# A change to a kernel

A Trainium2 kernel in Tile for eight cores. Each change is traced through the code before it is run; then its result is given, and at the end why.

## The inputs

From the reference program:

~~~python
D_MODEL = 2048
BATCH = 1
SEQ = 256
DEPTH = 1
HEAD_DIM = 128
ATTN_Q_HEADS = 16
ATTN_KV_HEADS = 4
ATTN_GROUP = ATTN_Q_HEADS // ATTN_KV_HEADS
IDX_HEADS = 16
IDX_DIM = 64
TOPK_MAX = 256
Q_BLOCK = 128
RET_HEADS = 8
RET_QK_DIM = 128
RET_V_DIM = 256
RET_CHUNK = 128
ROPE_BASE = 10000.0
D_FF = 4 * D_MODEL
EPS = 1e-6
ATTN_W = ATTN_Q_HEADS * HEAD_DIM
KV_W = ATTN_KV_HEADS * HEAD_DIM
IDX_Q_W = IDX_HEADS * IDX_DIM
RET_QK_W = RET_HEADS * RET_QK_DIM
RET_V_W = RET_HEADS * RET_V_DIM
IN_SPLITS = (ATTN_W, KV_W, KV_W, IDX_Q_W, IDX_DIM, IDX_HEADS,
             RET_QK_W, RET_QK_W, RET_V_W, RET_V_W, D_MODEL, D_MODEL)
D_IN = ATTN_W + 2 * KV_W + IDX_Q_W + IDX_DIM + IDX_HEADS + 2 * RET_QK_W + 2 * RET_V_W + 2 * D_MODEL
kernel_name = "hybrid_dsa_retention_gated_block"
_drawn_inputs = setup_float32
def setup_float32(seed: int = 0) -> dict:
    key = jax.random.key(0)
    ks = jax.random.split(key, 14)
    def w(k, shape, fan_in):
        return jax.random.normal(k, shape, jnp.float32) * fan_in ** -0.5
    def gain(k, shape):
        return 1.0 + 0.02 * jax.random.normal(k, shape, jnp.float32)
    return {
        "x": jax.random.normal(ks[0], (BATCH, SEQ, D_MODEL), jnp.float32),
        "ln1_g": gain(ks[1], (DEPTH, D_MODEL)),
        "w_in": w(ks[2], (DEPTH, D_MODEL, D_IN), D_MODEL),
        "q_norm_g": gain(ks[3], (DEPTH, HEAD_DIM)),
        "k_norm_g": gain(ks[4], (DEPTH, HEAD_DIM)),
        "ret_gn_g": gain(ks[5], (DEPTH, RET_V_W)),
        "ret_gn_b": 0.02 * jax.random.normal(ks[6], (DEPTH, RET_V_W), jnp.float32),
        "w_up_attn": w(ks[7], (DEPTH, ATTN_W, D_MODEL), ATTN_W),
        "w_up_ret": w(ks[8], (DEPTH, RET_V_W, D_MODEL), RET_V_W),
        "w_out": w(ks[9], (DEPTH, D_MODEL, D_MODEL), D_MODEL),
        "ln2_g": gain(ks[10], (DEPTH, D_MODEL)),
        "w_ff1": w(ks[11], (DEPTH, D_MODEL, D_FF), D_MODEL),
        "w_ff2": w(ks[12], (DEPTH, D_FF, D_MODEL), D_FF),
    }
def setup_float32(seed=0):
    import zlib
    import numpy as np
    out = dict(_drawn_inputs(seed))
    spreads = {}
    factors = {'ln1_g': 2.672,
     'q_norm_g': 8.0,
     'k_norm_g': 8.0,
     'ret_gn_g': 8.0,
     'ret_gn_b': 8.0,
     'ln2_g': 9.87}
    for name, (base, spread) in spreads.items():
        noise = np.random.default_rng([zlib.crc32(name.encode()), seed]).standard_normal(out[name].shape)
        drawn = base * np.exp(spread * noise) if base else spread * noise
        out[name] = __import__('jax').numpy.asarray(drawn.astype(out[name].dtype))
    for name, factor in factors.items():
        out[name] = (out[name] * factor).astype(out[name].dtype)
    return out
def setup_inputs():
    return {k: jnp.asarray(v).astype(jnp.bfloat16) for k, v in setup_float32(0).items()}
~~~

## The kernel

This version passes the check below.

~~~python
import numpy as np
from concourse import bass, mybir
BF = mybir.dt.bfloat16
F32 = mybir.dt.float32
ACTF = mybir.ActivationFunctionType
ALU = mybir.AluOpType
AX = mybir.AxisListType
G8 = [list(range(8))]
D = 2048
EPS = 1e-6
NEG = -1e30
O_AQ, O_AK, O_AV, O_IQ, O_IK, O_IW = 0, 2048, 2560, 3072, 4096, 4160
O_RQ, O_RK, O_RV, O_RG, O_GA, O_GB = 4176, 5200, 6224, 8272, 10320, 12368
SCALE = 128 ** -0.5
def input_shard_spec():
    return {}
def _tables():
    pos = np.arange(256, dtype=np.float64)
    inv = 10000.0 ** (-np.arange(0, 128, 2, dtype=np.float64) / 128)
    ang = pos[:, None] * inv[None]
    cs = np.stack([np.cos(ang), np.sin(ang)], 1)
    rot = np.zeros((8, 256, 2, 2, 64), np.float32)
    for h in range(8):
        lg = np.log(1.0 - 2.0 ** (-5.0 - h))
        gq = np.exp(lg * pos)
        gk = np.exp(-lg * pos) * SCALE
        rot[h, :, :, 0] = cs * gq[:, None, None]
        rot[h, :, :, 1] = cs * gk[:, None, None]
    ca = np.zeros((8, 32, 256), np.float32)
    for c in range(8):
        for t in range(2):
            for i in range(16):
                ca[c, t * 16 + i] = np.where(np.arange(256) <= t * 128 + 16 * c + i, 0.0, NEG)
    par = np.zeros((8, 128, 2), np.float32)
    par[0::2, :, 0] = 1.0
    par[1::2, :, 1] = 1.0
    return rot, ca, par
def kernel(tc, ins, outs):
    nc = tc.nc
    V, S, P, T, Y = nc.vector, nc.scalar, nc.gpsimd, nc.tensor, nc.sync
    rot_np, ca_np, par_np = _tables()
    rot_d = nc.inline_tensor(rot_np, name="rot_tab")
    par_d = nc.inline_tensor(par_np, name="par_tab")
    ca_d = nc.inline_tensor(ca_np, name="ca_tab")
    pid = nc.partition_id()
    c256 = pid * 256
    c128 = pid * 128
    kvo = O_AK + (pid % 2) * 512 + (pid // 2) * 128
    x_d = ins["x"][0]
    xv = x_d.rearrange("(t p) d -> p t d", p=128)
    w_in = ins["w_in"][0].rearrange("(k p) n -> p k n", p=128)
    w_ua = ins["w_up_attn"][0].rearrange("(k p) n -> p k n", p=128)
    w_ur = ins["w_up_ret"][0].rearrange("(k p) n -> p k n", p=128)
    w_o = ins["w_out"][0].rearrange("(k p) n -> p k n", p=128)
    w_1 = ins["w_ff1"][0].rearrange("(k p) n -> p k n", p=128)
    w_2 = ins["w_ff2"][0].rearrange("(k p) n -> p k n", p=128)
    out_d = outs[0][0]
    ds = bass.ds
    SYNC = mybir.DependencyInfo(mybir.DependencyClass.Sync, mybir.DependencyReason.DATA)
    hist = []
    def load(out, in_, slow=False, window=2.4, after=None):
        rows = 1
        for d in out.shape[:-1]:
            rows *= d
        run = out.shape[-1] * 2
        cost = rows * run / 333e3 * (2 if run < 512 else 1) + 0.02
        i = Y.dma_start(out, in_, allow_slow_non_contiguous=slow)
        if after is not None:
            tc.add_manual_dep(i.ins, after.ins.name, SYNC, reason="urgent exchange first")
        acc = 0.0
        for j in range(len(hist) - 1, -1, -1):
            if acc >= window:
                tc.add_manual_dep(i.ins, hist[j][0].ins.name, SYNC, reason="bounded loads in flight")
                break
            acc += hist[j][1]
        hist.append((i, cost))
    def ts(out, in0, s1, s2, op0, op1):
        return V.tensor_scalar(out, in0, s1, s2, op0, op1)
    def mul(out, in0, s1):
        return V.tensor_scalar(out, in0, s1, 0.0, ALU.mult, ALU.add)
    with (
        tc.sbuf_pool(name="cst", bufs=1) as cp,
        tc.sbuf_pool(name="agb", bufs=1) as ap,
        tc.sbuf_pool(name="wk", bufs=2) as wk,
        tc.sbuf_pool(name="wgt", bufs=1) as wp,
        tc.psum_pool(name="pm", bufs=4) as pm,
        tc.psum_pool(name="pt", bufs=2) as pt,
        tc.psum_pool(name="pa", bufs=2) as pa,
        tc.manual_schedule(engines={mybir.EngineType.PE, mybir.EngineType.SP, mybir.EngineType.Activation, mybir.EngineType.DVE, mybir.EngineType.Pool}),
    ):
        g1r = cp.tile([16, 128], BF, name="g1r")
        S.dma_start(g1r[:], ins["ln1_g"][0].rearrange("(k p) -> k p", p=128))
        e_b = ap.tile([128, 2, 256], BF, name="e_b")
        e_r = ap.tile([128, 8, 2, 256], BF, name="e_r", tag="e_ro")
        e_a = ap.tile([128, 8, 2, 256], BF, name="e_a")
        e_m = [ap.tile([128, 8, 2, 128], BF, name=f"e_m{h}") for h in range(2)]
        e_x = [ap.tile([128, 8, 2, 128], BF, name=f"e_x{h}") for h in range(2)]
        e_s = ap.tile([128, 8, 2], F32, name="e_s")
        e_sc = ap.tile([128, 512], F32, name="e_sc")
        sc = ap.tile([128, 2, 256], F32, name="sc")
        cc_cm = tc.collective(
            replica_groups=G8,
            shared_outs=[e_sc[:], e_b[:], e_r[:], e_a[:], e_x[0][:]],
            sems=5)
        cc = cc_cm.__enter__()
        sem_i = [0]
        def send(dst, src, **kw):
            sm_ = cc.sems[sem_i[0]]
            sem_i[0] += 1
            n = cc.remote_dma_broadcast_einops(dst, src, remote_sem=sm_, **kw)
            cc.wait_inc(sm_, n, acquire=[dst])
        idb = cp.tile([128, 128], BF, name="idb")
        P.memset(idb[:], 0.0)
        P.affine_select(out=idb[:], in_=idb[:], compare_op=ALU.not_equal, fill=1.0, base=0, pattern=[[-1, 128]], channel_multiplier=1)
        ones = cp.tile([128, 128], F32, name="ones")
        V.memset(ones[:], 1.0)
        idf = cp.tile([128, 128], F32, name="idf")
        V.tensor_copy(idf[:], idb[:])
        m3 = cp.tile([128, 384], F32, name="m3")
        V.memset(m3[:], 1.0)
        for o in (0, 256):
            P.affine_select(out=m3[:, o:o + 128], in_=m3[:, o:o + 128], compare_op=ALU.is_ge, fill=0.0, base=0, pattern=[[1, 128]], channel_multiplier=-1)
        sel = cp.tile([128, 2, 32], F32, name="sel")
        V.memset(sel[:], 0.0)
        for t in range(2):
            V.reduce_sum(sel[:, t, t * 16:t * 16 + 16], idf[:].rearrange("p (r i) -> p i r", i=16), axis=AX.X)
        onesb = cp.tile([128, 1], BF, name="onesb")
        V.memset(onesb[:], 1.0)
        mh = cp.tile([128, 3], F32, name="mh")
        V.memset(mh[:], -0.5)
        V.memset(sc[:, 0, 128:256], 0.0)
        warm = cp.tile([128, 1], F32, name="warm")
        S.activation(warm[:], mh[:, 0:1], ACTF.Tanh)
        xt = wp.tile([128, 2, D], BF, name="xt", tag="sE")
        for q in range(4):
            load(xt[:, :, q * 512:(q + 1) * 512], xv[:, :, q * 512:(q + 1) * 512])
        wi = wp.tile([128, 16, 208], BF, name="wi")
        for j in range(4):
            ks = slice(j * 4, j * 4 + 4)
            load(wi[:, ks, 0:128], w_in[:, ks, ds(O_IQ + c128, 128)])
            load(wi[:, ks, 128:208], w_in[:, ks, O_IK:O_IK + 80])
        wa = wp.tile([128, 16, 384], BF, name="wa", tag="sB")
        qkg = cp.tile([128, 2, 128], BF, name="qkg")
        gn = cp.tile([128, 2, 256], BF, name="gn")
        par = cp.tile([128, 2], F32, name="par")
        for j in range(4):
            ks = slice(j * 4, j * 4 + 4)
            load(wa[:, ks, 0:256], w_in[:, ks, ds(O_AQ + c256, 256)])
            load(wa[:, ks, 256:384], w_in[:, ks, ds(kvo, 128)])
        load(par[:], par_d[ds(pid, 1)].rearrange("o p s -> p (o s)"))
        for j in range(2):
            load(qkg[:, j], ins["q_norm_g" if j == 0 else "k_norm_g"][0].partition_broadcast(128))
            load(gn[:, j], ins["ret_gn_g" if j == 0 else "ret_gn_b"][0][ds(c256, 256)].partition_broadcast(128))
        ca = cp.tile([32, 256], F32, name="ca")
        load(ca[:], ca_d[ds(pid, 1)].rearrange("o p s -> (o p) s"))
        wr = wp.tile([128, 16, 512], BF, name="wr", tag="sA")
        rot = cp.tile([128, 2, 2, 2, 64], F32, name="rot", tag="c4")
        for j in range(2):
            ks = slice(j * 8, j * 8 + 8)
            load(wr[:, ks, 0:128], w_in[:, ks, ds(O_RQ + c128, 128)])
            load(wr[:, ks, 128:256], w_in[:, ks, ds(O_RK + c128, 128)])
            load(wr[:, ks, 256:512], w_in[:, ks, ds(O_RV + c256, 256)])
            load(rot[:, j], rot_d[ds(pid, 1), j * 128:(j + 1) * 128].rearrange("o p a b d -> p (o a) b d"))
        wg = wp.tile([128, 16, 256], BF, name="wg", tag="sD")
        for j in range(2):
            load(wg[:, j * 8:(j + 1) * 8], w_in[:, j * 8:(j + 1) * 8, ds(O_RG + c256, 256)])
        wab = wp.tile([128, 16, 2, 256], BF, name="wab", tag="sC")
        def load_wab(g, j, after=None):
            ks = slice(j * 8, j * 8 + 8)
            load(wab[:, ks, g], w_in[:, ks, ds((O_GA, O_GB)[g] + c256, 256)], after=after)
        for g, j in ((0, 0), (0, 1), (1, 0)):
            load_wab(g, j)
        xo = cp.tile([128, 2, 256], BF, name="xo", tag="c1a")
        load(xo[:], x_d[:, ds(c256, 256)].rearrange("(t p) d -> p t d", p=128))
        g2t = cp.tile([128, 2], BF, name="g2t")
        load(g2t[:], ins["ln2_g"][0][ds(c256, 256)].rearrange("(k p) -> p k", p=128), slow=True)
        g1f = cp.tile([128, 16], F32, name="g1f")
        hhl = wp.tile([128, 2, 16, 256], BF, name="hhl", tag="sH")
        hh, hl = hhl[:, 0], hhl[:, 1]
        ptg = pa.tile([128, 16], BF, name="ptg", tag="pa")
        T.transpose(ptg[:], g1r[:], idb[0:16, 0:16])
        V.tensor_copy(g1f[:], ptg[:])
        ptxs = [pt.tile([128, 4, 256], BF, name="ptx", tag="pt") for _ in range(2)] + [pa.tile([128, 4, 256], BF, name="ptx", tag="pa") for _ in range(2)]
        for kq, ptx in enumerate(ptxs):
            for k4 in range(4):
                k = kq * 4 + k4
                for t in range(2):
                    T.transpose(ptx[:, k4, t * 128:(t + 1) * 128], xt[:, t, k * 128:(k + 1) * 128], idb[:])
            for k4 in range(4):
                k = kq * 4 + k4
                S.activation(hh[:, k], ptx[:, k4], ACTF.Copy, scale=g1f[:, k:k + 1])
            for k4 in range(4):
                k = kq * 4 + k4
                V.scalar_tensor_tensor(hl[:, k], ptx[:, k4], g1f[:, k:k + 1], hh[:, k], ALU.mult, ALU.subtract)
        class Proj:
            def __init__(self, w, n, lo=False):
                self.ps = [pm.tile([128, 512], F32, name="ps", tag="pm") for _ in range(2)]
                self.w, self.n = w, n
                self.todo = []
                if lo:
                    for j in range(4):
                        self.todo += [(hh, k) for k in range(j * 4, j * 4 + 4)] + [(hl, k) for k in range(j * 4, j * 4 + 4)]
                else:
                    self.todo = [(hh, k) for k in range(16)]
                self.i = 0
            def run(self, cnt):
                for _ in range(cnt):
                    src, k = self.todo[self.i]
                    for t in range(2):
                        T.matmul(self.ps[t][:, 0:self.n], src[:, k, t * 128:(t + 1) * 128], self.w[:, k, 0:self.n],
                                 start=(self.i == 0), stop=(self.i == len(self.todo) - 1))
                    self.i += 1
        ms = cp.tile([128, 2, 2], F32, name="ms")
        for t in range(2):
            for j in range(2):
                junk = wk.tile([128, 1024], BF, name="junk", tag="junk", bufs=1)
                S.activation(junk[:], xt[:, t, j * 1024:(j + 1) * 1024], ACTF.Square, scale=float(D) ** -0.5, accum_out=ms[:, t, j:j + 1])
        mse = cp.tile([128, 2], F32, name="mse")
        V.scalar_tensor_tensor(mse[:], ms[:, :, 0], EPS, ms[:, :, 1], ALU.add, ALU.add)
        r = cp.tile([128, 2], F32, name="r")
        P.tensor_tensor(r[:], mse[:], mh[:, 0:2], ALU.pow)
        rh = cp.tile([128, 2], F32, name="rh")
        mul(rh[:], r[:], 0.5)
        rr = cp.tile([128, 2], F32, name="rr")
        V.tensor_tensor(rr[:], r[:], r[:], ALU.mult)
        g1 = Proj(wi, 208, lo=True)
        g1.run(32)
        psi = g1.ps
        iqk = cp.tile([128, 2, 256], F32, name="iqk", tag="c2a")
        iwt = cp.tile([128, 2, 2], F32, name="iwt")
        for t in range(2):
            S.activation(iqk[:, t, 0:128], psi[t][:, 0:128], ACTF.Copy)
            V.tensor_copy(iwt[:, t], psi[t][:, ds(192 + pid * 2, 2)])
        for t in range(2):
            mul(iqk[:, 1 - t, 192:256], psi[1 - t][:, 128:192], r[:, 1 - t:2 - t])
            S.activation(iqk[:, t, 128:192], psi[t][:, 128:192], ACTF.Copy, scale=r[:, t:t + 1])
        g4 = Proj(wa, 384)
        g4.run(2)
        iqT = cp.tile([128, 256], F32, name="iqT", tag="c1b")
        ikT = cp.tile([128, 256], F32, name="ikT")
        pti = [pt.tile([128, 256], F32, name="pti", tag="pt") for _ in range(2)]
        for q in range(2):
            for t in range(2):
                T.transpose(pti[q][:, t * 128:(t + 1) * 128], iqk[:, t, q * 128:(q + 1) * 128], idf[:])
        S.activation(iqT[:], pti[0][:], ACTF.Copy)
        V.tensor_copy(ikT[:], pti[1][:])
        g4.run(3)
        for t in range(2):
            n = 128 * (t + 1)
            if t == 1:
                g4.run(1)
            for h in range(2):
                pl = pa.tile([128, 512], F32, name="pl", tag="pa")
                T.matmul(pl[:, 0:n], iqT[h * 64:(h + 1) * 64, t * 128:(t + 1) * 128], ikT[h * 64:(h + 1) * 64, 0:n], start=True, stop=True)
                if h == 0:
                    ts(sc[:, t, 0:n], pl[:, 0:n], 0.0, iwt[:, t, 0:1], ALU.max, ALU.mult)
                else:
                    tmp = wk.tile([128, 256], F32, name="stmp", tag="f256", bufs=6)
                    ts(tmp[:, 0:n], pl[:, 0:n], 0.0, iwt[:, t, 1:2], ALU.max, ALU.mult)
                    V.tensor_tensor(sc[:, t, 0:n], sc[:, t, 0:n], tmp[:, 0:n], ALU.add)
        send(e_sc[:], sc[:].rearrange("p t f -> p (t f)"), rearrange="R (S i) f -> S (R i) f")
        g4.run(7)
        rbc = cp.tile([128, 256], F32, name="rbc", tag="c1b")
        prb = pa.tile([128, 512], F32, name="prb", tag="pa")
        for t in range(2):
            dg = wk.tile([128, 128], F32, name="dg", tag="dg")
            mul(dg[:], idf[:], rh[:, t:t + 1])
            T.matmul(prb[:, t * 128:(t + 1) * 128], ones[:], dg[:], start=True, stop=True)
        V.tensor_copy(rbc[:], prb[:, 0:256])
        psw = pa.tile([32, 256], F32, name="psw", tag="pa")
        for t in range(2):
            T.matmul(psw[:], sel[:, t], e_sc[:, t * 256:(t + 1) * 256], start=(t == 0), stop=(t == 1))
        work = cp.tile([32, 256], F32, name="work", tag="c1c")
        bsel = cp.tile([32, 256], BF, name="bsel")
        V.tensor_tensor(work[:], psw[:], ca[:], ALU.add)
        m8 = cp.tile([32, 8], F32, name="m8")
        def topk(n):
            for _ in range(n):
                V.max(m8[:], work[:])
                V.match_replace(work[:], m8[:], work[:], -3e38)
        ts(qkg[:, 1], qkg[:, 1], par[:, 0:1], par[:, 1:2], ALU.mult, ALU.add)
        topk(4)
        g4.run(3)
        psa = g4.ps
        aqk = cp.tile([128, 2, 2, 128], BF, name="aqk")
        kvp = cp.tile([128, 2, 128], BF, name="kvp")
        s3 = cp.tile([128, 2, 3], F32, name="s3")
        rn = cp.tile([128, 2, 3], F32, name="rn")
        for t in range(2):
            sq = wk.tile([128, 3, 128], BF, name="sq", tag="sq", bufs=1)
            for h in range(3):
                S.activation(sq[:, h], psa[t][:, h * 128:(h + 1) * 128], ACTF.Square, scale=128 ** -0.5, accum_out=s3[:, t, h:h + 1])
            ts(rn[:, t], s3[:, t], rr[:, t:t + 1], EPS, ALU.mult, ALU.add)
            P.tensor_tensor(rn[:, t], rn[:, t], mh[:], ALU.pow)
        topk(2)
        for t in range(2):
            ts(rn[:, t, 2:3], rn[:, t, 2:3], par[:, 0:1], par[:, 1:2], ALU.mult, ALU.add)
            mul(rn[:, t], rn[:, t], r[:, t:t + 1])
            V.scalar_tensor_tensor(kvp[:, t], psa[t][:, 256:384], rn[:, t, 2:3], qkg[:, 1], ALU.mult, ALU.mult)
        send(e_x[0][:], kvp[:], repeat="R p t d -> S p R t d")
        for t in range(2):
            for h in range(2):
                V.scalar_tensor_tensor(aqk[:, t, h], psa[t][:, h * 128:(h + 1) * 128], rn[:, t, h:h + 1], qkg[:, 0], ALU.mult, ALU.mult)
        topk(2)
        bt = wk.tile([32, 256], F32, name="bt", tag="f256", bufs=6)
        ts(bt[:], work[:], -2e38, NEG, ALU.is_gt, ALU.mult)
        hold_b = V.tensor_tensor(bsel[:], bt[:], ca[:], ALU.add)
        send(e_b[:], bsel[:], repeat="R (t i) f -> S (R i) t f", sizes={"t": 2})
        load_wab(1, 1, hold_b)
        wur = wp.tile([128, 16, 256], BF, name="wur", tag="sU")
        wua = wp.tile([128, 16, 256], BF, name="wua", tag="sV")
        wo = wp.tile([128, 16, 256], BF, name="wo")
        def load_sq(w, d, after):
            for j in range(2):
                ks = slice(j * 8, j * 8 + 8)
                load(w[:, ks], d[:, ks, ds(c256, 256)], after=after)
        load_sq(wua, w_ua, hold_b)
        load_sq(wur, w_ur, hold_b)
        load_sq(wo, w_o, hold_b)
        g2 = Proj(wr, 512)
        g2.run(13)
        aT = cp.tile([128, 3, 256], BF, name="aT")
        pta = pt.tile([128, 4, 128], BF, name="pta", tag="pt")
        for h in range(2):
            for t in range(2):
                T.transpose(pta[:, h * 2 + t], aqk[:, t, h], idb[:])
        S.activation(aT[:, 0:2], pta[:].rearrange("p (h t) d -> p h (t d)", h=2), ACTF.Copy)
        pr = cp.tile([128, 2, 2, 256], BF, name="pr", tag="c2b")
        pe = wk.tile([128, 2, 2, 256], BF, name="pe", tag="junk", bufs=1)
        def score(t):
            n = 128 * (t + 1)
            pss = pa.tile([128, 2, 256], F32, name="pss", tag="pa")
            for h in range(2):
                T.matmul(pss[:, h, 0:n], aT[:, h, t * 128:(t + 1) * 128], aT[:, 2, 0:n], start=True, stop=False)
                T.matmul(pss[:, h, 0:n], idb[:], e_b[:, t, 0:n], start=False, stop=True)
            mx = wk.tile([128, 2], F32, name="mx", tag="mx")
            V.reduce_max(mx[:], pss[:, :, 0:n], axis=AX.X)
            nm = wk.tile([128, 2], F32, name="nm", tag="nm")
            mul(nm[:], mx[:], -SCALE)
            ls = wk.tile([128, 2], F32, name="ls", tag="ls")
            for h in range(2):
                S.activation(pe[:, t, h, 0:n], pss[:, h, 0:n], ACTF.Exp, bias=nm[:, h:h + 1], scale=SCALE, accum_out=ls[:, h:h + 1])
            return ls
        def normal(t, ls):
            n = 128 * (t + 1)
            rl = wk.tile([128, 2], F32, name="rl", tag="rl")
            V.reciprocal(rl[:], ls[:])
            for h in range(2):
                mul(pr[:, h, t, 0:n], pe[:, t, h, 0:n], rl[:, h:h + 1])
        g2.run(3)
        psr = g2.ps
        rqk = cp.tile([128, 2, 2, 2, 64], BF, name="rqk")
        rv = cp.tile([128, 2, 256], BF, name="rv")
        def rotary(t):
            xin = psr[t][:, 0:256].rearrange("p (q h d) -> p q h d", q=2, h=2)
            t1 = wk.tile([128, 2, 2, 64], F32, name="rt1", tag="f256", bufs=6)
            t2 = wk.tile([128, 2, 2, 64], F32, name="rt2", tag="f256", bufs=6)
            for h in range(2):
                V.scalar_tensor_tensor(t1[:, :, h], xin[:, :, h], r[:, t:t + 1], rot[:, t, 0], ALU.mult, ALU.mult)
                V.scalar_tensor_tensor(t2[:, :, h], xin[:, :, h], r[:, t:t + 1], rot[:, t, 1], ALU.mult, ALU.mult)
            V.tensor_tensor(rqk[:, t, :, 0], t1[:, :, 0], t2[:, :, 1], ALU.subtract)
            V.tensor_tensor(rqk[:, t, :, 1], t1[:, :, 1], t2[:, :, 0], ALU.add)
        rotary(0)
        for t in range(2):
            S.activation(rv[:, t], psr[t][:, 256:512], ACTF.Copy, scale=r[:, t:t + 1])
        kv = cp.tile([128, 2, 2, 128], BF, name="kv")
        S.activation(kv[:], e_x[0][:, ds((pid // 2) * 2, 2)], ACTF.Copy)
        av = kv[:, 1]
        g3 = Proj(wg, 256)
        g3.run(4)
        ptk = pt.tile([128, 256], BF, name="ptk", tag="pt")
        for t in range(2):
            T.transpose(ptk[:, t * 128:(t + 1) * 128], kv[:, 0, t], idb[:])
        S.activation(aT[:, 2], ptk[:], ACTF.Copy)
        g3.run(3)
        ls0 = score(0)
        ls1 = score(1)
        rotary(1)
        normal(0, ls0)
        normal(1, ls1)
        ug = cp.tile([128, 2, 2, 256], F32, name="ug", tag="c4")
        class Gate:
            def __init__(self, g, ct):
                self.g, self.ct, self.k = g, ct, 0
            def run(self, cnt):
                g, ct = self.g, self.ct
                if self.k == 0:
                    self.pg = pm.tile([128, 256], F32, name="pg", tag="pm")
                for _ in range(cnt):
                    k = self.k
                    T.matmul(self.pg[:], wab[:, k, g, ct * 128:(ct + 1) * 128], hh[:, k], start=(k == 0), stop=(k == 15))
                    self.k += 1
            def done(self):
                self.run(16 - self.k)
                tg = wk.tile([128, 256], F32, name="tg", tag="f256", bufs=6)
                V.tensor_tensor(tg[:], self.pg[:], rbc[:], ALU.mult)
                S.activation(ug[:, self.g, self.ct], tg[:], ACTF.Tanh)
        w1 = [wp.tile([128, 16, 512], BF, name=f"w1_{j}", tag="s" + "BA"[j]) for j in range(2)]
        def load_w1(j, qs, after=None):
            for q in qs:
                ks = slice(q * 4, q * 4 + 4)
                load(w1[j][:, ks], w_1[:, ks, ds(pid * 1024 + j * 512, 512)], after=after)
        load_w1(0, range(1))
        w2 = [None] * 4
        def load_w2(j, after, qs=(0, 1)):
            if w2[j] is None:
                w2[j] = wp.tile([128, 16, 256], BF, name=f"w2_{j}", tag="s" + "DEUV"[j])
            for q in qs:
                ks = slice(q * 8, q * 8 + 8)
                load(w2[j][:, ks], w_2[:, j * 16 + q * 8:j * 16 + q * 8 + 8, ds(c256, 256)], after=after)
        pTt = cp.tile([128, 2, 3, 128], BF, name="pTt")
        oaT = cp.tile([128, 2, 256], BF, name="oaT")
        ga0, ga1, gb0, gb1 = [Gate(g, ct) for g in range(2) for ct in range(2)]
        g3.run(9)
        us = []
        for t in range(2):
            u = wk.tile([128, 256], F32, name="u", tag="f256", bufs=6)
            S.activation(u[:], g3.ps[t][:, 0:256], ACTF.Tanh, scale=rh[:, t:t + 1])
            us.append(u)
        ga0.run(4)
        ptr = pt.tile([128, 4, 128], BF, name="ptr", tag="pt")
        for q in range(2):
            for t in range(2):
                T.transpose(ptr[:, q * 2 + t], rqk[:, t, q].rearrange("p h d -> p (h d)"), idb[:])
        rT = cp.tile([128, 2, 256], BF, name="rT")
        S.activation(rT[:], ptr[:].rearrange("p (q t) d -> p q (t d)", q=2), ACTF.Copy)
        ga0.run(4)
        for h in range(2):
            ptp = pt.tile([128, 3, 128], BF, name="ptp", tag="pt")
            T.transpose(ptp[:, 0], pr[:, h, 0, 0:128], idb[:])
            T.transpose(ptp[:, 1], pr[:, h, 1, 0:128], idb[:])
            T.transpose(ptp[:, 2], pr[:, h, 1, 128:256], idb[:])
            S.activation(pTt[:, h], ptp[:], ACTF.Copy)
        ga0.run(2)
        pin = pa.tile([128, 512], F32, name="pin", tag="pa")
        T.matmul(pin[:, 0:256], rT[:, 1, 0:128], rT[:, 0, 0:256], start=True, stop=True)
        T.matmul(pin[:, 256:384], rT[:, 1, 128:256], rT[:, 0, 128:256], start=True, stop=True)
        inn = cp.tile([128, 384], BF, name="inn")
        V.tensor_tensor(inn[:], pin[:, 0:384], m3[:], ALU.mult)
        sgg = cp.tile([128, 2, 256], F32, name="sgg")
        sgb = cp.tile([128, 2, 256], F32, name="sgb", tag="c2d")
        for t in range(2):
            u = us[t]
            V.scalar_tensor_tensor(u[:], u[:], 1.0, g3.ps[t][:, 0:256], ALU.add, ALU.mult)
            V.scalar_tensor_tensor(sgg[:, t], u[:], rh[:, t:t + 1], gn[:, 0], ALU.mult, ALU.mult)
            V.scalar_tensor_tensor(sgb[:, t], u[:], rh[:, t:t + 1], gn[:, 1], ALU.mult, ALU.mult)
        ga0.run(4)
        po = pa.tile([128, 2, 256], F32, name="po", tag="pa")
        for h in range(2):
            T.matmul(po[:, h, 0:128], av[:, 0], pTt[:, h, 0], start=True, stop=True)
            T.matmul(po[:, h, 128:256], av[:, 0], pTt[:, h, 1], start=True, stop=False)
            T.matmul(po[:, h, 128:256], av[:, 1], pTt[:, h, 2], start=False, stop=True)
        hold_a = S.activation(oaT[:], po[:], ACTF.Copy)
        send(e_a[:], oaT[:], repeat="R p f t -> S p R f t")
        py = pa.tile([128, 2, 256], F32, name="py", tag="pa")
        T.matmul(py[:, 0], inn[:, 0:128], rv[:, 0], start=True, stop=True)
        T.matmul(py[:, 1], inn[:, 128:256], rv[:, 0], start=True, stop=False)
        T.matmul(py[:, 1], inn[:, 256:384], rv[:, 1], start=False, stop=True)
        orb = cp.tile([128, 2, 256], BF, name="orb")
        mv = cp.tile([128, 2, 2], F32, name="mv")
        rsd = cp.tile([128, 2], F32, name="rsd")
        for t in range(2):
            st = wk.tile([128, 6], F32, name="st", tag="st")
            V.bn_stats(st[:], py[:, t])
            V.bn_aggr(mv[:, t], st[:])
        ts(rsd[:], mv[:, :, 1], EPS, 0.0, ALU.add, ALU.add)
        P.tensor_tensor(rsd[:], rsd[:], mh[:, 0:2], ALU.pow)
        yns = []
        for t in range(2):
            yn = wk.tile([128, 256], F32, name="yn", tag="f256", bufs=6)
            V.scalar_tensor_tensor(yn[:], py[:, t], mv[:, t, 0:1], sgg[:, t], ALU.subtract, ALU.mult)
            yns.append(yn)
        for t in range(2):
            V.scalar_tensor_tensor(orb[:, t], yns[t][:], rsd[:, t:t + 1], sgb[:, t], ALU.mult, ALU.add)
        ga0.done()
        ga1.done()
        gb0.run(4)
        pto = pt.tile([128, 2, 256], BF, name="pto", tag="pt")
        for f in range(2):
            for t in range(2):
                T.transpose(pto[:, f, t * 128:(t + 1) * 128], orb[:, t, f * 128:(f + 1) * 128], idb[:])
        orT = cp.tile([128, 2, 256], BF, name="orT")
        hold_r = V.tensor_copy(orT[:], pto[:])
        send(e_r[:], orT[:], repeat="R p f t -> S p R f t")
        gb0.done()
        gb1.done()
        load_w1(0, range(1, 4), hold_r)
        load_w1(1, range(2), hold_r)
        ptx2 = pt.tile([128, 2, 256], BF, name="ptx2", tag="pt")
        for f in range(2):
            for t in range(2):
                T.transpose(ptx2[:, f, t * 128:(t + 1) * 128], xo[:, t, f * 128:(f + 1) * 128], idb[:])
        xoT = cp.tile([128, 2, 256], F32, name="xoT")
        V.tensor_copy(xoT[:], ptx2[:])
        g2f = cp.tile([128, 2], F32, name="g2f")
        V.tensor_copy(g2f[:], g2t[:])
        g2h = cp.tile([128, 2], F32, name="g2h")
        mul(g2h[:], g2f[:], 0.5)
        xgT = cp.tile([128, 2, 256], F32, name="xgT")
        for ct in range(2):
            mul(xgT[:, ct], xoT[:, ct], g2f[:, ct:ct + 1])
        e_h = [wp.tile([128, 8, 8, 128], BF, name=f"e_h{h}", tag="s" + "HC"[h]) for h in range(2)]
        cc_cm.__exit__(None, None, None)
        cc2_cm = tc.collective(replica_groups=G8, shared_outs=[e_m[0][:], e_m[1][:], e_x[0][:], e_x[1][:], e_s[:], e_h[0][:], e_h[1][:]], sems=10)
        cc = cc2_cm.__enter__()
        sem_i[0] = 0
        mT = [cp.tile([128, 2, 128], BF, name=f"mT{h}") for h in range(2)]
        hs = [slice(0, 128), slice(128, 256)]
        pus = [pm.tile([128, 2, 2, 128], F32, name="pu", tag="pm") for _ in range(2)]
        m1s = [wk.tile([128, 2, 128], F32, name="m1", tag="m1") for _ in range(2)]
        def up(s, h):
            w, e = ((wur, e_r), (wua, e_a))[s]
            for ct in range(2):
                for k in range(16):
                    T.matmul(pus[h][:, s, ct], w[:, k, ct * 128:(ct + 1) * 128], e[:, k // 2, k % 2, hs[h]], start=(k == 0), stop=(k == 15))
        for h in range(2):
            up(1, h)
            V.scalar_tensor_tensor(m1s[h][:], ug[:, 0, :, hs[h]], 1.0, pus[h][:, 1], ALU.add, ALU.mult)
        for h in range(2):
            up(0, h)
            m2 = wk.tile([128, 2, 128], F32, name="m2", tag="f256", bufs=6)
            V.scalar_tensor_tensor(m2[:], ug[:, 1, :, hs[h]], 1.0, pus[h][:, 0], ALU.add, ALU.mult)
            hold_m = V.tensor_tensor(mT[h][:], m1s[h][:], m2[:], ALU.add)
            send(e_m[h][:], mT[h][:], repeat="R p f t -> S p R f t")
        load_w1(1, range(2, 3), hold_m)
        x2T = cp.tile([128, 2, 256], F32, name="x2T", tag="c2a")
        x2g = [cp.tile([128, 2, 128], BF, name=f"x2g{h}") for h in range(2)]
        for h in range(2):
            pxs = [pm.tile([128, 128], F32, name="px", tag="pm") for _ in range(2)]
            for ct in range(2):
                px = pxs[ct]
                for k in range(16):
                    T.matmul(px[:], wo[:, k, ct * 128:(ct + 1) * 128], e_m[h][:, k // 2, k % 2], start=(k == 0), stop=(k == 15))
                hold_x = V.scalar_tensor_tensor(x2g[h][:, ct], px[:], g2h[:, ct:ct + 1], xgT[:, ct, hs[h]], ALU.mult, ALU.add)
            send(e_x[h][:], x2g[h][:], repeat="R p f t -> S p R f t")
            for ct in range(2):
                V.scalar_tensor_tensor(x2T[:, ct, hs[h]], pxs[ct][:], 0.5, xoT[:, ct, hs[h]], ALU.mult, ALU.add)
        load_w1(1, range(3, 4), hold_x)
        for j in range(2):
            load_w2(j, hold_x)
        load_w2(2, hold_x, (0,))
        x2q = cp.tile([128, 2, 256], BF, name="x2q", tag="c1a")
        S.activation(x2q[:], x2T[:], ACTF.Square, scale=float(D) ** -0.5)
        hT = [cp.tile([128, 8, 128], BF, name=f"hT{h}", tag="c2" + "ed"[h]) for h in range(2)]
        def ff1(h, j):
            pf = pm.tile([128, 4, 128], F32, name="pf", tag="pm")
            for ct in range(4):
                for k in range(16):
                    T.matmul(pf[:, ct], w1[j][:, k, ct * 128:(ct + 1) * 128], e_x[h][:, k // 2, k % 2], start=(k == 0), stop=(k == 15))
            rl_ = wk.tile([128, 4, 128], F32, name="rl_", tag="rl_")
            S.activation(rl_[:], pf[:], ACTF.Relu)
            return V.tensor_tensor(hT[h][:, j * 4:(j + 1) * 4], rl_[:], rl_[:], ALU.mult)
        ff1(0, 0)
        pss2 = pa.tile([128, 512], F32, name="pss2", tag="pa")
        for t in range(2):
            for ct in range(2):
                T.matmul(pss2[:, t:t + 1], x2q[:, ct, hs[t]], onesb[:], start=(ct == 0), stop=(ct == 1))
        ssb = cp.tile([128, 2], F32, name="ssb")
        V.tensor_copy(ssb[:], pss2[:, 0:2])
        send(e_s[:], ssb[:], repeat="R p t -> S p R t")
        x2k = cp.tile([128, 2, 256], F32, name="x2k", tag="c2b")
        pxk = pt.tile([128, 2, 256], F32, name="pxk", tag="pt")
        for t in range(2):
            for ct in range(2):
                T.transpose(pxk[:, t, ct * 128:(ct + 1) * 128], x2T[:, ct, hs[t]], idf[:])
        V.tensor_copy(x2k[:], pxk[:])
        hold_h = ff1(0, 1)
        send(e_h[0][:], hT[0][:], repeat="R p f t -> S p R f t")
        load_w2(2, hold_h, (1,))
        load_w2(3, hold_h)
        s2 = cp.tile([128, 2], F32, name="s2")
        V.reduce_sum(s2[:], e_s[:].rearrange("p r t -> p t r"), axis=AX.X)
        r2 = cp.tile([128, 2], F32, name="r2")
        ts(s2[:], s2[:], EPS, 0.0, ALU.add, ALU.add)
        V.reciprocal(r2[:], s2[:])
        ff1(1, 0)
        ff1(1, 1)
        send(e_h[1][:], hT[1][:], repeat="R p f t -> S p R f t")
        for t, lo, n in ((0, 0, 256), (1, 0, 128), (1, 128, 128)):
            pz = pm.tile([128, 256], F32, name="pz", tag="pm")
            for k in range(64):
                T.matmul(pz[:, 0:n], e_h[t][:, k // 8, k % 8], w2[k // 16][:, k % 16, lo:lo + n], start=(k == 0), stop=(k == 63))
            ob = cp.tile([128, n], BF, name=f"ob{t}{lo}")
            V.scalar_tensor_tensor(ob[:], pz[:, 0:n], r2[:, t:t + 1], x2k[:, t, lo:lo + n], ALU.mult, ALU.add)
            eo = e_m[t][:].rearrange("p a b c -> p (a b c)")[:, lo * 8:(lo + n) * 8].rearrange("p (r f) -> p r f", r=8)
            send(eo, ob[:], repeat="R p f -> S p R f")
            Y.dma_start(out_d[t * 128:(t + 1) * 128, :].rearrange("p (r f) -> p r f", r=8)[:, :, lo:lo + n], eo)
        cc2_cm.__exit__(None, None, None)
~~~

## The check

Each version is built for the chip and then run in the instruction-level simulator with its race detector on. The run must end, and the outputs must be finite and agree with the reference within bounds. A version can fail by a data race, a semaphore race, a deadlock, NaN or inf, wrong values, a read of memory that it has not written, or a refusal by the build. The simulator fills memory that was never written with NaN and refuses most reads of bytes that still belong to an earlier tile. Tile gives a tile its slot at its first write; tiles of one tag take their slots in the order in which the code first writes them, while other ready work may be reordered; a deadlock over slots is found when the kernel is built. The race detector takes semaphore waits and drains, with what follows from them, as order. Queue order serves between TensorE's matmuls and transposes, except in the row-tile case below; on another engine it does not order a compute instruction's write after an earlier compute instruction's read, whatever the distance. It also counts as data races, when nothing orders them, two engines on one PSUM bank and 32-partition quadrant, reads included; two matmuls from different row tiles of one tiling mode into one bank and quadrant; and two Pool instructions in which different Q7 cores both read or both write the same 16 partitions, the cores being counted from each operand's start partition. A wait on an engine's compute instruction covers its earlier compute instructions. Most reads of SBUF or PSUM bytes last written under another tensor's name are refused, padding included.

## Change 1, to the kernel above

~~~diff
--- before.py
+++ after.py
@@ -279,7 +279,7 @@
                 V.max(m8[:], work[:])
                 V.match_replace(work[:], m8[:], work[:], -3e38)
         ts(qkg[:, 1], qkg[:, 1], par[:, 0:1], par[:, 1:2], ALU.mult, ALU.add)
-        topk(4)
+        topk(2)
         g4.run(3)
         psa = g4.ps
         aqk = cp.tile([128, 2, 2, 128], BF, name="aqk")
@@ -292,20 +292,20 @@
                 S.activation(sq[:, h], psa[t][:, h * 128:(h + 1) * 128], ACTF.Square, scale=128 ** -0.5, accum_out=s3[:, t, h:h + 1])
             ts(rn[:, t], s3[:, t], rr[:, t:t + 1], EPS, ALU.mult, ALU.add)
             P.tensor_tensor(rn[:, t], rn[:, t], mh[:], ALU.pow)
-        topk(2)
+        topk(3)
         for t in range(2):
             ts(rn[:, t, 2:3], rn[:, t, 2:3], par[:, 0:1], par[:, 1:2], ALU.mult, ALU.add)
             mul(rn[:, t], rn[:, t], r[:, t:t + 1])
             V.scalar_tensor_tensor(kvp[:, t], psa[t][:, 256:384], rn[:, t, 2:3], qkg[:, 1], ALU.mult, ALU.mult)
         send(e_x[0][:], kvp[:], repeat="R p t d -> S p R t d")
-        for t in range(2):
-            for h in range(2):
-                V.scalar_tensor_tensor(aqk[:, t, h], psa[t][:, h * 128:(h + 1) * 128], rn[:, t, h:h + 1], qkg[:, 0], ALU.mult, ALU.mult)
-        topk(2)
+        topk(3)
         bt = wk.tile([32, 256], F32, name="bt", tag="f256", bufs=6)
         ts(bt[:], work[:], -2e38, NEG, ALU.is_gt, ALU.mult)
         hold_b = V.tensor_tensor(bsel[:], bt[:], ca[:], ALU.add)
         send(e_b[:], bsel[:], repeat="R (t i) f -> S (R i) t f", sizes={"t": 2})
+        for t in range(2):
+            for h in range(2):
+                V.scalar_tensor_tensor(aqk[:, t, h], psa[t][:, h * 128:(h + 1) * 128], rn[:, t, h:h + 1], qkg[:, 0], ALU.mult, ALU.mult)
         load_wab(1, 1, hold_b)
         wur = wp.tile([128, 16, 256], BF, name="wur", tag="sU")
         wua = wp.tile([128, 16, 256], BF, name="wua", tag="sV")
@@ -352,14 +352,23 @@
         rqk = cp.tile([128, 2, 2, 2, 64], BF, name="rqk")
         rv = cp.tile([128, 2, 256], BF, name="rv")
         def rotary(t):
-            xin = psr[t][:, 0:256].rearrange("p (q h d) -> p q h d", q=2, h=2)
             t1 = wk.tile([128, 2, 2, 64], F32, name="rt1", tag="f256", bufs=6)
             t2 = wk.tile([128, 2, 2, 64], F32, name="rt2", tag="f256", bufs=6)
-            for h in range(2):
-                V.scalar_tensor_tensor(t1[:, :, h], xin[:, :, h], r[:, t:t + 1], rot[:, t, 0], ALU.mult, ALU.mult)
-                V.scalar_tensor_tensor(t2[:, :, h], xin[:, :, h], r[:, t:t + 1], rot[:, t, 1], ALU.mult, ALU.mult)
-            V.tensor_tensor(rqk[:, t, :, 0], t1[:, :, 0], t2[:, :, 1], ALU.subtract)
-            V.tensor_tensor(rqk[:, t, :, 1], t1[:, :, 1], t2[:, :, 0], ALU.add)
+            tabs = [rot[:, t, i].unsqueeze(2).to_broadcast([128, 2, 2, 64]) for i in range(2)]
+            if t == 0:
+                xin = psr[t][:, 0:256].rearrange("p (q h d) -> p q h d", q=2, h=2)
+                V.scalar_tensor_tensor(t1[:], xin, r[:, t:t + 1], tabs[0], ALU.mult, ALU.mult)
+                V.scalar_tensor_tensor(t2[:], xin, r[:, t:t + 1], tabs[1], ALU.mult, ALU.mult)
+                E = V
+            else:
+                xs = wk.tile([128, 2, 2, 64], F32, name="xs", tag="f256", bufs=6)
+                S.activation(xs[:].rearrange("p q h d -> p (q h d)"), psr[t][:, 0:256], ACTF.Copy, scale=r[:, t:t + 1])
+                P.tensor_tensor(t1[:], xs[:], tabs[0], ALU.mult)
+                P.tensor_tensor(t2[:], xs[:], tabs[1], ALU.mult)
+                E = P
+            E.tensor_tensor(rqk[:, t, :, 0], t1[:, :, 0], t2[:, :, 1], ALU.subtract)
+            E.tensor_tensor(rqk[:, t, :, 1], t1[:, :, 1], t2[:, :, 0], ALU.add)
+        rotary(1)
         rotary(0)
         for t in range(2):
             S.activation(rv[:, t], psr[t][:, 256:512], ACTF.Copy, scale=r[:, t:t + 1])
@@ -375,7 +384,6 @@
         g3.run(3)
         ls0 = score(0)
         ls1 = score(1)
-        rotary(1)
         normal(0, ls0)
         normal(1, ls1)
         ug = cp.tile([128, 2, 2, 256], F32, name="ug", tag="c4")
@@ -402,12 +410,10 @@
                 load(w1[j][:, ks], w_1[:, ks, ds(pid * 1024 + j * 512, 512)], after=after)
         load_w1(0, range(1))
         w2 = [None] * 4
-        def load_w2(j, after, qs=(0, 1)):
-            if w2[j] is None:
-                w2[j] = wp.tile([128, 16, 256], BF, name=f"w2_{j}", tag="s" + "DEUV"[j])
-            for q in qs:
-                ks = slice(q * 8, q * 8 + 8)
-                load(w2[j][:, ks], w_2[:, j * 16 + q * 8:j * 16 + q * 8 + 8, ds(c256, 256)], after=after)
+        def load_w2(j, after):
+            w2[j] = wp.tile([128, 2, 2048], BF, name=f"w2_{j}", tag="s" + "DEUV"[j])
+            for q in range(2):
+                load(w2[j][:, q], w_2[:, ds(pid * 8 + j * 2 + q, 1)].rearrange("p o n -> p (o n)"), after=after)
         pTt = cp.tile([128, 2, 3, 128], BF, name="pTt")
         oaT = cp.tile([128, 2, 256], BF, name="oaT")
         ga0, ga1, gb0, gb1 = [Gate(g, ct) for g in range(2) for ct in range(2)]
@@ -416,7 +422,12 @@
         for t in range(2):
             u = wk.tile([128, 256], F32, name="u", tag="f256", bufs=6)
             S.activation(u[:], g3.ps[t][:, 0:256], ACTF.Tanh, scale=rh[:, t:t + 1])
+            ts(u[:], u[:], 1.0, rh[:, t:t + 1], ALU.add, ALU.mult)
+            V.tensor_tensor(u[:], u[:], g3.ps[t][:, 0:256], ALU.mult)
             us.append(u)
+        sgg = cp.tile([128, 2, 256], F32, name="sgg")
+        for t in range(2):
+            P.tensor_tensor(sgg[:, t], us[t][:], gn[:, 0], ALU.mult)
         ga0.run(4)
         ptr = pt.tile([128, 4, 128], BF, name="ptr", tag="pt")
         for q in range(2):
@@ -437,13 +448,6 @@
         T.matmul(pin[:, 256:384], rT[:, 1, 128:256], rT[:, 0, 128:256], start=True, stop=True)
         inn = cp.tile([128, 384], BF, name="inn")
         V.tensor_tensor(inn[:], pin[:, 0:384], m3[:], ALU.mult)
-        sgg = cp.tile([128, 2, 256], F32, name="sgg")
-        sgb = cp.tile([128, 2, 256], F32, name="sgb", tag="c2d")
-        for t in range(2):
-            u = us[t]
-            V.scalar_tensor_tensor(u[:], u[:], 1.0, g3.ps[t][:, 0:256], ALU.add, ALU.mult)
-            V.scalar_tensor_tensor(sgg[:, t], u[:], rh[:, t:t + 1], gn[:, 0], ALU.mult, ALU.mult)
-            V.scalar_tensor_tensor(sgb[:, t], u[:], rh[:, t:t + 1], gn[:, 1], ALU.mult, ALU.mult)
         ga0.run(4)
         po = pa.tile([128, 2, 256], F32, name="po", tag="pa")
         for h in range(2):
@@ -465,11 +469,13 @@
             V.bn_aggr(mv[:, t], st[:])
         ts(rsd[:], mv[:, :, 1], EPS, 0.0, ALU.add, ALU.add)
         P.tensor_tensor(rsd[:], rsd[:], mh[:, 0:2], ALU.pow)
+        sgb = cp.tile([128, 2, 256], F32, name="sgb", tag="c2d")
         yns = []
         for t in range(2):
             yn = wk.tile([128, 256], F32, name="yn", tag="f256", bufs=6)
             V.scalar_tensor_tensor(yn[:], py[:, t], mv[:, t, 0:1], sgg[:, t], ALU.subtract, ALU.mult)
             yns.append(yn)
+            V.tensor_tensor(sgb[:, t], us[t][:], gn[:, 1], ALU.mult)
         for t in range(2):
             V.scalar_tensor_tensor(orb[:, t], yns[t][:], rsd[:, t:t + 1], sgb[:, t], ALU.mult, ALU.add)
         ga0.done()
@@ -499,9 +505,9 @@
         xgT = cp.tile([128, 2, 256], F32, name="xgT")
         for ct in range(2):
             mul(xgT[:, ct], xoT[:, ct], g2f[:, ct:ct + 1])
-        e_h = [wp.tile([128, 8, 8, 128], BF, name=f"e_h{h}", tag="s" + "HC"[h]) for h in range(2)]
+        e_f = wp.tile([128, 4, 8, 128], BF, name="e_f", tag="sC")
         cc_cm.__exit__(None, None, None)
-        cc2_cm = tc.collective(replica_groups=G8, shared_outs=[e_m[0][:], e_m[1][:], e_x[0][:], e_x[1][:], e_s[:], e_h[0][:], e_h[1][:]], sems=10)
+        cc2_cm = tc.collective(replica_groups=G8, shared_outs=[e_m[0][:], e_m[1][:], e_x[0][:], e_x[1][:], e_s[:], e_f[:]], sems=13)
         cc = cc2_cm.__enter__()
         sem_i[0] = 0
         mT = [cp.tile([128, 2, 128], BF, name=f"mT{h}") for h in range(2)]
@@ -536,9 +542,8 @@
             for ct in range(2):
                 V.scalar_tensor_tensor(x2T[:, ct, hs[h]], pxs[ct][:], 0.5, xoT[:, ct, hs[h]], ALU.mult, ALU.add)
         load_w1(1, range(3, 4), hold_x)
-        for j in range(2):
+        for j in range(4):
             load_w2(j, hold_x)
-        load_w2(2, hold_x, (0,))
         x2q = cp.tile([128, 2, 256], BF, name="x2q", tag="c1a")
         S.activation(x2q[:], x2T[:], ACTF.Square, scale=float(D) ** -0.5)
         hT = [cp.tile([128, 8, 128], BF, name=f"hT{h}", tag="c2" + "ed"[h]) for h in range(2)]
@@ -558,31 +563,63 @@
         ssb = cp.tile([128, 2], F32, name="ssb")
         V.tensor_copy(ssb[:], pss2[:, 0:2])
         send(e_s[:], ssb[:], repeat="R p t -> S p R t")
+        ff1(1, 0)
         x2k = cp.tile([128, 2, 256], F32, name="x2k", tag="c2b")
         pxk = pt.tile([128, 2, 256], F32, name="pxk", tag="pt")
         for t in range(2):
             for ct in range(2):
                 T.transpose(pxk[:, t, ct * 128:(ct + 1) * 128], x2T[:, ct, hs[t]], idf[:])
         V.tensor_copy(x2k[:], pxk[:])
-        hold_h = ff1(0, 1)
-        send(e_h[0][:], hT[0][:], repeat="R p f t -> S p R f t")
-        load_w2(2, hold_h, (1,))
-        load_w2(3, hold_h)
         s2 = cp.tile([128, 2], F32, name="s2")
         V.reduce_sum(s2[:], e_s[:].rearrange("p r t -> p t r"), axis=AX.X)
         r2 = cp.tile([128, 2], F32, name="r2")
         ts(s2[:], s2[:], EPS, 0.0, ALU.add, ALU.add)
         V.reciprocal(r2[:], s2[:])
-        ff1(1, 0)
+        ff1(0, 1)
         ff1(1, 1)
-        send(e_h[1][:], hT[1][:], repeat="R p f t -> S p R f t")
-        for t, lo, n in ((0, 0, 256), (1, 0, 128), (1, 128, 128)):
-            pz = pm.tile([128, 256], F32, name="pz", tag="pm")
-            for k in range(64):
-                T.matmul(pz[:, 0:n], e_h[t][:, k // 8, k % 8], w2[k // 16][:, k % 16, lo:lo + n], start=(k == 0), stop=(k == 63))
-            ob = cp.tile([128, n], BF, name=f"ob{t}{lo}")
-            V.scalar_tensor_tensor(ob[:], pz[:, 0:n], r2[:, t:t + 1], x2k[:, t, lo:lo + n], ALU.mult, ALU.add)
+        fT = wp.tile([128, 4, 8, 128], BF, name="fT", tag="sH")
+        obs = [cp.tile([128, 256], BF, name=f"ob{t}") for t in range(2)]
+        def part(c, g0, gn_, eng):
+            t, hf = c // 2, c % 2
+            pz = pm.tile([128, 4, 128], F32, name="pz", tag="pm")
+            for k in range(8):
+                w = w2[k // 2][:, k % 2].rearrange("p (s f) -> p s f", s=8)
+                T.matmul(pz[:, 0:gn_], hT[t][:, k], w[:, g0:g0 + gn_, hf * 128:(hf + 1) * 128], start=(k == 0), stop=(k == 7))
+            if eng is S:
+                S.activation(fT[:, c, g0:g0 + gn_], pz[:, 0:gn_], ACTF.Copy)
+            else:
+                V.tensor_copy(fT[:, c, g0:g0 + gn_], pz[:, 0:gn_])
+        def swap(c):
+            send(e_f[:, c], fT[:, c], rearrange="R p s f -> s p R f")
+        def total(c):
+            t, hf = c // 2, c % 2
+            lo = hf * 128
+            pq = pa.tile([128, 128], F32, name="pq", tag="pa")
+            for k in range(8):
+                T.matmul(pq[:], idb[:], e_f[:, c, k], start=(k == 0), stop=(k == 7))
+            V.scalar_tensor_tensor(obs[t][:, lo:lo + 128], pq[:], r2[:, t:t + 1], x2k[:, t, lo:lo + 128], ALU.mult, ALU.add)
+        def store(t, lo, n):
             eo = e_m[t][:].rearrange("p a b c -> p (a b c)")[:, lo * 8:(lo + n) * 8].rearrange("p (r f) -> p r f", r=8)
-            send(eo, ob[:], repeat="R p f -> S p R f")
+            send(eo, obs[t][:, lo:lo + n], repeat="R p f -> S p R f")
             Y.dma_start(out_d[t * 128:(t + 1) * 128, :].rearrange("p (r f) -> p r f", r=8)[:, :, lo:lo + n], eo)
+        part(0, 0, 4, S)
+        part(0, 4, 4, V)
+        swap(0)
+        part(1, 0, 4, S)
+        part(1, 4, 4, V)
+        swap(1)
+        total(0)
+        part(2, 0, 4, S)
+        part(2, 4, 4, V)
+        swap(2)
+        total(1)
+        store(0, 0, 256)
+        part(3, 0, 4, S)
+        part(3, 4, 2, V)
+        total(2)
+        store(1, 0, 128)
+        part(3, 6, 2, S)
+        swap(3)
+        total(3)
+        store(1, 128, 128)
         cc2_cm.__exit__(None, None, None)
~~~

### Trace

1. Hunks in diff order.
   - `topk(4)`, `topk(2)`, `topk(2)` become 2, 3, 3. The four `aqk` writes move below the `e_b` send.
   - `rotary`: broadcast tables, t=1 on Activation and Pool, new `xs` in tag `f256`. `rotary(1)` moves ahead of `rotary(0)` and leaves the place after `score`.
   - `load_w2`: `[128, 2, 2048]` tiles of row blocks `pid*8+j*2+q`, tags sD, sE, sU, sV.
   - `us` finished early on DVE, `sgg` on Pool, `sgb` (c2d) later from `us`.
   - `e_h` pair replaced by `e_f` (sC). `sems` goes from 10 to 13. All w2 loads come after `hold_x`.
   - Tail: `ff1` order 00, 10, 01, 11, new `fT` (sH), `part`, `swap`, `total`, `store`.

2. Is the selection still complete? 2+3+3 = 8 rounds, as 4+2+2 was. `work` is touched by nothing between them, and `bt` still reads it after the last. The result is the same.

3. Can late `aqk` stall PE? The `aqk` writes read `psa`, which holds two of four `pm` slots. g1 holds the other two, and g2 takes those. The PE order is g2.run(13), the `pta` transposes (need `aqk`), g2.run(3), then g3, which needs the `psa` slots. `aqk` on DVE follows only `bsel`, which waits on no g2 result. No cycle forms.

4. Are the rotary operands right? `rot_np` is [head, pos, cos/sin, q/k, 64], so `rot[:, t, i]` is [128, 2(q/k), 64]. `unsqueeze(2)` and the broadcast give [128, 2, 2(h), 64] with step 0 over h, matching `xin` as (q, h, d). The old loop used the same table for both h. The DVE form has one PSUM input (`xin`), an SBUF table and a [128,1] scalar, with three free dimensions each.

5. Is the Pool branch legal? The Trainium skill says GpSimd cannot touch PSUM. `xs` is filled by `S.activation(xs..., psr[t][:, 0:256], ...)`, so Pool reads only SBUF: `xs`, `rot`, `t1`, `t2`. Every operand starts at partition 0, so each Q7 core keeps its own 16 partitions. t1 and t2 to `rqk` on Pool is a tracked dependency. `psr[0]` is read by DVE and by Activation for `rv[0]`; the same-bank accesses of two engines are serialised by Tile. `psr[1]` is now read by Activation alone.

6. Do six `f256` slots suffice? First writes run: stmp, stmp, bt, xs, t1, t2, t1', t2', u0, u1, yn0, yn1, then four tg, two m2. The seventh, t1', needs a finished stmp. u0 and u1 stay live to `sgb`. With yn0 and yn1 that is four, and the rotary temporaries have no later reader than `rqk`. The gate `tg` writes follow the `sgb` and `orb` reads in DVE order. `xs` is written before t1 and t2, so the earlier `tile()` call of t1 does not matter. This closes.

7. Is the gating algebra kept? `u` becomes (tanh+1)*rh, then times the raw g3 projection, in place at identical addresses. `sgg = us*gn[:,0]` and `sgb = us*gn[:,1]` equal the old products. `V.tensor_tensor(u[:], u[:], g3.ps...)` has one PSUM input. Pool reads `us` before its `pow` on `rsd`, and nothing writes `us` afterwards. `sgb` in c2d precedes `hT[1]`, whose first write is in `ff1(1, 0)`, long after `orb`.

8. Does the new FF2 split use matching rows? Core pid computes hidden columns pid*1024 + j*512 + ct*128, stored in `hT[h][:, j*4+ct]`: block pid*8+k for k=0..7. `part` uses `w2[k // 2][:, k % 2]`: k=0 gives block pid*8, k=3 gives j=1, q=1, block pid*8+3, and k=7 gives j=3, q=1, pid*8+7. They match. The largest, pid 7, reaches block 63 of 64. Each tile is 8192 bytes, as before.

9. Are the w2 slots free? sD held `wg` (g3), sE held `xt`, sU and sV held `wur` and `wua`, all read before `hold_x`'s producers on PE. The loads wait through Tile and `hold_x`, and no such reader waits on a w2 load.

10. Is `part` sound? `pz` [128,4,128] fp32 is 2048 bytes, one bank; N is 512 or 256. The moving slice takes column s*256 + hf*128 + f, rank s's own half. One start/stop group per tile. Copies fill `fT[:, c]` groups 0-3 and 4-7; for c=3, 0-3, 4-5 and 6-7. All eight are written before `swap(3)`. Partials are rounded to bf16, a small relative error on a bf16 output.

11. Does `swap` place data where `total` reads? "R p s f -> s p R f" gives receiver s, from sender R, `fT[:, c, s, :]` at `e_f[:, c, R, :]`. `total` adds the eight through `idb` in fp32 PSUM, then applies `r2` and `x2k`. Both are produced on DVE earlier. `wait_inc(..., acquire=[dst])` stands between arrival and the read, so no byte of `e_f[:, c]` is read unwritten.

12. Semaphore count: e_m 2, e_x 2, e_s 1, swaps 4, stores 3 make 12 of 13. Each send has its own; the thirteenth is never waited upon.

13. Can `e_f`, `fT` or `e_m` be overwritten early? `e_f` (8192 bytes) follows `wab` in sC, as `e_h[1]` did. `fT` follows `hhl` in sH after the gates and is local. A peer's store into `e_m[t]` follows its `total`, which needs every core's swap, itself after that core's `wo` matmuls that read `e_m`. The causal chain covers the remote write.

14. Could the tail deadlock? DVE waits for `e_s` before `ff1(0, 1)`'s multiply, but every core sends `e_s` before that, from `ssb`. PE waits in `total(0)` after parts 0 and 1, which need no peer's later work; `total(3)` follows `swap(3)`. `pa` and `pm` slots turn over in order. `store(1, 0, 128)` sends `obs[1]` columns 0-127 while `total(3)` writes 128-255, disjoint bytes.

15. No step yields a fault. The riskiest new access is the read of `e_f[:, c, k]` after a lowercase-axis rearrange, closed by `cc.wait_inc(sm_, n, acquire=[dst])` and the index match in step 11. Residual doubt rests on the builder's handling of the broadcast operands and the spare semaphore. The forecast is a pass.

Verdict before the run: it passes the check (chance of passing: 80 in 100).

### Result

The version was refused by the build.

~~~text
AssertionError: scalar_tensor_tensor: in1 lowers to [[512, 128], [64, 2], [0, 2], [1, 64]], which has 3 free dimensions of more than one element; the compiler back end takes at most two besides the partition dimension (contiguous dimensions merge: slice or rearrange the operand so that they do, or issue one scalar_tensor_tensor per outer index) (the compiler back end: "ScalarTensorTensor instruction requires 2D or 3D inputs")
~~~

## Trying a fix

The message is about `in1` of a `scalar_tensor_tensor`: `[512, 128]` is the partition dimension, since a row of `rot` holds 2*2*2*64 = 512 elements. `[64, 2]` is q, `[0, 2]` the head half repeated by `unsqueeze(2).to_broadcast`, and `[1, 64]` is d. Step 0 between steps 64 and 1 keeps the three free dimensions from merging, and the limit is two. The change set it off by passing `tabs[0]` and `tabs[1]` to the two DVE calls of the `t == 0` branch. Step 4 counted three free dimensions and accepted them. The repair can drop the repeated dimension: one call per h, with `rot[:, t, i]`, whose q and d merge to 128 elements, and two-dimensional slices of `xin` and of the output. The Pool calls are `tensor_tensor`, which the message does not name, and `rotary(1)` stands before `rotary(0)`, so they likely passed this check already. They stay as they are.

~~~diff
--- before.py
+++ after.py
@@ -358,6 +358,7 @@
             if t == 0:
                 xin = psr[t][:, 0:256].rearrange("p (q h d) -> p q h d", q=2, h=2)
-                V.scalar_tensor_tensor(t1[:], xin, r[:, t:t + 1], tabs[0], ALU.mult, ALU.mult)
-                V.scalar_tensor_tensor(t2[:], xin, r[:, t:t + 1], tabs[1], ALU.mult, ALU.mult)
+                for h in range(2):
+                    V.scalar_tensor_tensor(t1[:, :, h], xin[:, :, h], r[:, t:t + 1], rot[:, t, 0], ALU.mult, ALU.mult)
+                    V.scalar_tensor_tensor(t2[:, :, h], xin[:, :, h], r[:, t:t + 1], rot[:, t, 1], ALU.mult, ALU.mult)
                 E = V
             else:
~~~

The four calls have the operand shapes that the passing kernel built, and together they write all of `t1` and `t2` before the subtraction and addition read them. No tile, slot or semaphore is added. The remaining risk lies in what the refusal may have hidden: the broadcast operand of the Pool `tensor_tensor` calls, the `s` axis of the new exchange, the unused thirteenth semaphore and the bf16 partial sums. None shows a fault in the code, so a pass is likely. Chance of passing: 82 in 100.

The patched version passed the check.

The run confirms the cause and that nothing else in the version fails the check. The patch cures the fault for the check; it was not run on a chip. It adds no order and gives up one part of the change: for `t == 0`, one call per table becomes two, one for each `h`. A loop over q, with the table still broadcast over h, would also leave two free dimensions. The Pool `tensor_tensor` calls keep their tables and are accepted.

## Why change 1 failed

The rule is the message's own: a `scalar_tensor_tensor` operand may keep at most two free dimensions of more than one element after merging. Two neighbours merge only when the outer step equals the inner step times the inner count, which a broadcast axis between two real ones prevents. Before the change the loop over `h` protected these lines, because each call read the table without the repeated axis.

On a chip. The build refuses this version, so no program exists and nothing reaches a chip.

The trace in hindsight. Step 4 is the wrong step. It ended "with three free dimensions each" and took that count as legal without asking how many this instruction accepts. The printed diff gave a hint: the removed lines issued one call per `h`, and no `scalar_tensor_tensor` elsewhere in the passing kernel has an operand with three free dimensions that do not merge. That hint does not prove a limit. Counted after merging, `t1[:]` and `xin` are dense and keep one; only the table keeps three.

Step 15's "No step yields a fault" fails for the same reason; it left a doubt on the "broadcast operands" unresolved. The 12 sends against `sems=13` in step 12 recount correctly, and the patched version passes with the spare semaphore.

To carry over. For a new or widened `scalar_tensor_tensor`, such as a per-index loop folded into one call, write each tensor operand as [step, count] pairs, broadcast or not, merge what is contiguous, and check that at most two free dimensions of more than one element remain.
